# A change to a kernel

A Trainium2 kernel in raw Bass. Each change is traced through the code before it is run; then its result is given, and at the end why.

## The inputs

From the reference program:

~~~python
D_MODEL = 1024
BATCH = 1
SEQ = 512
DEPTH = 2
CHUNK = 64
Q_BLOCK = 128
DSA_Q_BLOCK = 64
ROPE_THETA = 10000.0
HEAD_DIM = 64
LN_EPS = 1e-5
DIFF_HEADS = 4
DIFF_V_DIM = 2 * HEAD_DIM
DSA_HEADS = 8
IDX_HEADS = 4
DSA_TOPK_MAX = 256
IDX_W_SCALE = (IDX_HEADS * HEAD_DIM) ** -0.5
FOX_HEADS = 8
N_BRANCH = 3
BRANCH_WIDTH = 512
N_EXPERTS = 32
N_GROUPS = 4
EXPERTS_PER_GROUP = N_EXPERTS // N_GROUPS
TOP_K = 2
D_EXPERT = 512
MOE_BLOCK = 128
DEEPNORM_ALPHA = (2 * DEPTH) ** 0.25
DEEPNORM_BETA = (8 * DEPTH) ** -0.25
DIFF_QK_WIDTH = DIFF_HEADS * 2 * HEAD_DIM
DIFF_V_WIDTH = DIFF_HEADS * DIFF_V_DIM
DSA_WIDTH = DSA_HEADS * HEAD_DIM
IDX_Q_WIDTH = IDX_HEADS * HEAD_DIM
FOX_WIDTH = FOX_HEADS * HEAD_DIM
IN_SPLITS = (DIFF_QK_WIDTH, DIFF_QK_WIDTH, DIFF_V_WIDTH,
             DSA_WIDTH, DSA_WIDTH, DSA_WIDTH,
             IDX_Q_WIDTH, HEAD_DIM, IDX_HEADS,
             FOX_WIDTH, FOX_WIDTH, FOX_WIDTH, FOX_HEADS,
             N_BRANCH * D_MODEL)
def setup_inputs(seed: int = 0) -> dict:
    key = jax.random.key(seed)
    ks = jax.random.split(key, 20)
    def nrm(k, shape, scale):
        return jax.random.normal(k, shape, jnp.float32) * scale
    x = nrm(ks[0], (BATCH, SEQ, D_MODEL), 1.0)
    offset = jax.random.randint(ks[1], (BATCH, 1), 0, SEQ, dtype=jnp.int32)
    positions = offset + jnp.arange(SEQ, dtype=jnp.int32)[None, :]
    return {
        'x': x,
        'positions': positions,
        'ln_in_g': 1.0 + nrm(ks[2], (D_MODEL,), 0.02),
        'ln_in_b': nrm(ks[3], (D_MODEL,), 0.02),
        'w_in': nrm(ks[4], (DEPTH, D_MODEL, IN_WIDTH), D_MODEL ** -0.5),
        'b_forget': 3.0 + nrm(ks[5], (DEPTH, FOX_HEADS), 0.5),
        'diff_lam': nrm(ks[6], (DEPTH, 4, HEAD_DIM), 0.1),
        'diff_norm_g': 1.0 + nrm(ks[7], (DEPTH, DIFF_V_DIM), 0.02),
        'w_br': nrm(ks[8], (DEPTH, N_BRANCH, BRANCH_WIDTH, D_MODEL),
                    BRANCH_WIDTH ** -0.5 * DEEPNORM_BETA),
        'w_o': nrm(ks[9], (DEPTH, D_MODEL, D_MODEL), D_MODEL ** -0.5 * DEEPNORM_BETA),
        'ln1_g': 1.0 + nrm(ks[10], (DEPTH, D_MODEL), 0.02),
        'ln1_b': nrm(ks[11], (DEPTH, D_MODEL), 0.02),
        'w_router': nrm(ks[12], (D_MODEL, N_EXPERTS), D_MODEL ** -0.5),
        'b_router': nrm(ks[13], (N_EXPERTS,), 0.01),
        'w_gate': nrm(ks[14], (DEPTH, N_EXPERTS, D_MODEL, D_EXPERT), D_MODEL ** -0.5),
        'w_up': nrm(ks[15], (DEPTH, N_EXPERTS, D_MODEL, D_EXPERT), D_MODEL ** -0.5),
        'w_down': nrm(ks[16], (DEPTH, N_EXPERTS, D_EXPERT, D_MODEL),
                      D_EXPERT ** -0.5 * DEEPNORM_BETA),
        'ln2_g': 1.0 + nrm(ks[17], (DEPTH, D_MODEL), 0.02),
        'ln2_b': nrm(ks[18], (DEPTH, D_MODEL), 0.02),
    }
def setup_inputs(seed=0):
    import zlib
    import numpy as np
    out = dict(_drawn_inputs(seed))
    spreads = {}
    factors = {'diff_norm_g': 3.552}
    for name, (base, spread) in spreads.items():
        noise = np.random.default_rng([zlib.crc32(name.encode()), seed]).standard_normal(out[name].shape)
        drawn = base * np.exp(spread * noise) if base else spread * noise
        out[name] = __import__('jax').numpy.asarray(drawn.astype(out[name].dtype))
    for name, factor in factors.items():
        out[name] = (out[name] * factor).astype(out[name].dtype)
    return out
~~~

## The kernel

This version passes the check below. Parts that the changes do not touch are left out, as marked.

~~~python
import math
from contextlib import ExitStack
import numpy as np
import concourse.bass as bass
from concourse import mybir
ALU = mybir.AluOpType
ACT = mybir.ActivationFunctionType
AX = mybir.AxisListType
F32 = mybir.dt.float32
BF16 = mybir.dt.bfloat16
I32 = mybir.dt.int32
F32R = mybir.dt.float32r
# ... lines 13 to 15 left out
NT = T // P
D = 1024
KD = D // P
DEPTH = 2
# ... lines 20 to 23 left out
ALPHA = (2 * DEPTH) ** 0.25
# ... lines 25 to 49 left out
NTURN = NEXP // EPT
# ... lines 51 to 63 left out
UNIT = PIECE // 4
MAGIC = 12582912.0
PI_LO = 3.1415925
C1, C2 = 6.28125, 0.0019350051879882812
C3 = 2 * math.pi - C1 - C2
class Signal:
    def __init__(self, book, name, sem, turns=NTURN):
        self.book, self.sem, self.turns = book, sem, turns
# ... lines 72 to 75 left out
    def tick(self, key=None, by=1):
        s = self.book.scope
        self.n[s] += by
        if key is not None:
            self.marks[key] = (s, self.n[s])
        return by
# ... lines 82 to 95 left out
    def at(self, key, l=0, i=NTURN - 1):
        s, n = self.marks.get(key, ("pre", 0))
        return self.value(s, n, l, i)
# ... lines 99 to 113 left out
        self.read = read
def trunk(nc, book, ins, out):
# ... lines 116 to 121 left out
    with ExitStack() as ctx:
        def sb(name, shape, dt=F32):
            return ctx.enter_context(nc.sbuf_tensor(name, shape, dt))
        def signal(name, turns=NTURN):
            return Signal(book, name, ctx.enter_context(nc.semaphore(name)), turns)
        ps = ctx.enter_context(nc.psum_tensor("ps", [P, 8, 512], F32))
        bank = [Bank(book, b, ps[:, b, :], ctx.enter_context(nc.semaphore(f"bank{b}_full")),
                     ctx.enter_context(nc.semaphore(f"bank{b}_read"))) for b in range(8)]
# ... lines 130 to 142 left out
        ident = cf[:, 0:P]
# ... lines 144 to 160 left out
        norm_g = sb("norm_g", [P, P])
        iw = sb("iw", [P, NT, IDX_H])
        small = sb("small", [P, 36])
        stats = sb("stats", [P, NT, 2, 6])
        moments = sb("moments", [P, NT, 2])
# ... lines 166 to 199 left out
        ln_params = {key: (scr[:, at:at + D], scr[:, at + D:at + 2 * D]) for key, at in ln_at.items()}
# ... lines 201 to 221 left out
        both = scr[:, RT + 816:RT + 880].bitcast(BF16).rearrange("p (t e) -> p t e", e=NEXP)
# ... lines 223 to 256 left out
        x_land = [signal(f"x_land{t}") for t in range(NT)]
# ... lines 258 to 269 left out
        dve_seq = signal("dve_seq")
# ... lines 271 to 298 left out
        h_back = signal("h_back")
        first_ready = signal("first_ready")
        rows_written = signal("rows_written")
        xin_land = [signal(f"xin_land{n}") for n in range(2)]
        y_stored = [signal(f"y_stored{n}") for n in range(2)]
        ysb_free = [signal(f"ysb_free{n}") for n in range(2)]
# ... lines 305 to 310 stand in the diff
        over_w = signal("over_w")
        over_col = signal("over_col")
        over_x = signal("over_x")
# ... lines 314 to 327 left out
        in_slot = {name: n % MRING for n, name in enumerate(pieces)}
# ... lines 329 to 393 left out
        with nc.Block() as block:
            def over_load(sp, one, j, b):
# ... lines 396 to 398 left out
                for s, w in enumerate((w_gate, w_up, w_down)):
                    src = w[one, bass.ds(e, 1)].rearrange("o q p c -> p (o q c)")
                    sp.dma_start(ring[:, s, :], src).then_inc(over_w.sem, over_w.tick(by=16))
# ... lines 402 to 405 left out
            def alone(eng):
                eng.sem_inc(idle, 1)
# ... lines 408 to 424 left out
            def _(sp):
                book.scope = "pre"
                def index_weights(one, key):
                    s = in_slot["idx"]
                    for src, dst in ((w_in[one, :, COL["iq"]:COL["iw"]], idx_cols[:, :, 0:320]),
                                     (w_in[one, :, COL["ik"]:COL["iw"] + 32], idx_cols[:, :, 320:416]),
                                     (w_in[one, :, COL["ff"]:COL["ff"] + 8], idx_cols[:, :, 416:424])):
                        sp.dma_start(dst, src.rearrange("o (k p) c -> p (o k) c", p=P)).then_inc(
# ... lines 433 to 437 left out
                for t in range(NT):
                    sp.dma_start(h[:, t, :], x[0, tok(t), :]).then_inc(x_land[t].sem, x_land[t].tick("x", 16))
                for src, dst in ((ln_in_g, ln_params["ln0"][0]), (ln_in_b, ln_params["ln0"][1])):
                    sp.dma_start(dst, src.partition_broadcast(P)).then_inc(ln0_land.sem, ln0_land.tick("ln0", 16))
                index_weights(slice(0, 1), "idx pre")
                for src, dst in ((c_bf16, cb[:, :]),
                                 (w_router.rearrange("(k p) e -> p k e", p=P), wr[:, :].rearrange("p (k e) -> p k e", e=NEXP)),
                                 (b_router.partition_broadcast(P), br[:, :])):
                    sp.dma_start(dst, src).then_inc(const_land.sem, const_land.tick("all", 16))
                count_blocks(sp)
                with sp.Fori(0, DEPTH) as l:
# ... lines 449 to 460 left out
                    for n, name in enumerate(pieces):
# ... lines 462 to 464 left out
                        if n == MRING:
                            sp.wait_ge(h_ready.sem, h_ready.start(l))
                            alone(sp)
                            for src, dst in (
# ... lines 469 to 473 left out
                                sp.dma_start(dst, src).then_inc(small_land.sem, small_land.tick("all", 16))
# ... lines 475 to 484 left out
                        for src, dst in parts:
                            sp.dma_start(dst, src).then_inc(land[s].sem, land[s].tick(name, 16))
                    def expert_piece(n, key, cuts=1):
                        e, m = PIECES[n]
                        s, e = expert_slot(e, m), slice(e, e + 1)
                        src = (w_gate, w_up, w_down)[m][one, e].rearrange("o q p c -> p (o q c)")
                        for q in range(cuts):
                            part = slice(q * PIECE // cuts, (q + 1) * PIECE // cuts)
                            sp.dma_start(slots[s][:, part], src[:, part]).then_inc(land[s].sem, land[s].tick(key, 16))
# ... lines 494 to 523 left out
                    for q in range(4):
                        cut = slice(q * UNIT, (q + 1) * UNIT)
                        for w, s in ((w_gate, gate_s), (w_up, up_s)):
                            sp.dma_start(s[:, cut], w[one, last].rearrange("o q p c -> p (o q c)")[:, cut]).then_inc(
                                last_gu[q].sem, last_gu[q].tick("gu", 16))
                    used(piece_ahead(3 * EPT - 1))
                    for q in range(4):
                        cut = slice(q * UNIT, (q + 1) * UNIT)
                        sp.dma_start(down_s[:, cut], w_down[one, last].rearrange("o q p c -> p (o q c)")[:, cut]).then_inc(
                            last_down[q].sem, last_down[q].tick("down", 16))
                    used(LN_LAST)
                    for src, dst in zip((ln2_g, ln2_b), ln_params["ln2"]):
                        sp.dma_start(dst, src[one, :].rearrange("o c -> (o c)").partition_broadcast(P)).then_inc(
                            ln2_land.sem, ln2_land.tick("ln2", 16))
                    used(H_LAST)
                    sp.dma_start(h[:, :, :], h_rows.rearrange("(t p a) c -> p t (a c)", p=P, a=2)).then_inc(
                        h_back.sem, h_back.tick("h", 16))
# ... lines 541 to 556 left out
                for t in range(NT):
                    sp.wait_ge(h_ready.sem, h_ready.at(("ln2", t), DEPTH - 1))
# ... lines 559 to 563 left out
            def _(pe):
                mm = nc.tensor.matmul
                turn = {"pj": 0}
                def free(b, l=0, i=0):
                    pe.wait_ge(bank[b].read, bank[b].full.now(l, i))
                def filled(ins, b, key):
                    book.where[key] = b
                    ins.then_inc(bank[b].full.sem, bank[b].full.tick(key))
                def in_sbuf(b, key, l=0, i=NTURN - 1):
                    pe.wait_ge(bank[b].read, bank[b].full.at(key, l, i))
                def transpose_tile(key, t, l=0):
                    pe.wait_ge(h_ready.sem, h_ready.at((key, t), l))
                    for half in range(2):
                        b = 2 * (t % 2) + half
                        free(b, l)
                        for k in range(4):
                            kd = 4 * half + k
                            ins = nc.tensor.transpose(bank[b].t[:, k * P:(k + 1) * P],
                                                      h[:, t, kd * P:(kd + 1) * P], ident)
                        filled(ins, b, (key, t, half))
                def transpose_h(key, l=0):
                    for t in range(NT):
                        transpose_tile(key, t, l)
                        for _ in range((0, 0, 2, 4)[t]):
                            mm(bank[6].t, ident, h[:, t, 0:512], start=True, stop=True)
                def split_product(out, a, b, first, last):
                    mm(out, a[0], b[1], start=first, stop=False)
                    mm(out, a[1], b[0], start=False, stop=False)
                    return mm(out, a[0], b[0], start=False, stop=last)
                def unit(name, q, l):
                    pe.wait_ge(lo_ready.sem, lo_ready.start(l) if unit_no[name, q] < 2 else lo_ready.at((name, q), l))
                    parts = [unit_part(part, name, q) for part in (w_hi, w_lo)]
                    return lambda k, c=slice(None): [part[:, k, c] for part in parts]
                def hT(k, c=slice(None)):
                    return hT_hi[:, k, c], hT_lo[:, k, c]
                def project(key, l, name, q, b=None):
                    if b is None:
# ... lines 601 to 603 left out
                    free(b, l)
# ... lines 605 to 607 left out
                def projected(keys, l, name, first=0):
                    for n, key in enumerate(keys):
# ... lines 610 to 797 left out
                def route(l):
# ... lines 799 to 822 left out
                    pe.wait_ge(dve_seq.sem, dve_seq.at("places", l))
# ... lines 824 to 864 left out
                def expert_turn(l, i):
# ... lines 866 to 887 left out
                    for e in range(EPT):
# ... lines 889 to 893 left out
                        in_sbuf(2 + 2 * n, ("gu", e), l, i)
                        free(3 + 2 * n, l, i)
# ... lines 896 to 898 left out
                        free(6 + n, l, i)
                        in_sbuf(3 + 2 * n, ("ht", e), l, i)
# ... lines 901 to 903 left out
                def over_block(l, j, b):
# ... lines 905 to 910 left out
                    pe.wait_ge(over_h.sem, over_h.value("over", 1, 0, b))
                    alone(pe)
                    turn_hidden(0, 3).then_inc(over_ht.sem, over_ht.tick())
# ... lines 914 to 929 stand in the diff
                transpose_h("ln0")
                pe.wait_ge(const_land.sem, const_land.at("all"))
                for b in range(4, 8):
                    pe.sem_inc(bank[b].full.sem, bank[b].full.tick())
                    pe.sem_inc(bank[b].read, 1)
                pe.sem_inc(over_y.sem, over_y.tick())
                count_blocks(pe)
                with pe.Fori(0, DEPTH) as l:
                    book.scope = "layer"
                    for b in range(4):
                        pe.wait_ge(bank[b].read, bank[b].full.now(l))
# ... lines 941 to 949 left out
                        book.scope = "pair"
                        expert_turn(l, i)
                    book.scope = "tail"
# ... lines 953 to 959 stand in the diff
            @block.scalar
            def _(act):
                rope_n = [0]
                split = [0]
                def filled(b, key, l=0, i=NTURN - 1):
                    act.wait_ge(bank[b].full.sem, bank[b].full.at(key, l, i))
                def in_sbuf(b, key, l=0, i=NTURN - 1):
                    act.wait_ge(bank[b].read, bank[b].full.at(key, l, i))
                def copy(dst, b, src, scale=1.0):
                    nc.scalar.activation(dst, src, ACT.Copy, scale=scale).then_inc(bank[b].read, 1)
                def take_hT(key, l=0, tiles=range(NT)):
                    for t in tiles:
                        for half in range(2):
                            b = 2 * (t % 2) + half
                            filled(b, (key, t, half), l)
                            nc.scalar.activation(hT_hi[:, 4 * half:4 * half + 4, tok(t)], bank[b].t.rearrange(
                                "p (k c) -> p k c", c=P), ACT.Copy).then_inc(hT_hi_ready.sem,
                                                                            hT_hi_ready.tick((key, t, half)))
# ... lines 978 to 987 left out
                def split_first(when, l=0):
                    s = in_slot["idx"]
                    for q in range(2):
                        act.wait_ge(land[s].sem, land[s].at("idx " + when, l))
                        nc.scalar.activation(unit_part(w_hi, "idx", q), raw_unit("idx", q), ACT.Copy).then_inc(
                            hi_ready.sem, hi_ready.tick((when, q)))
                def take_z(key, l, scale=1.0, after=None):
# ... lines 995 to 1005 left out
                    ins.then_inc(bank[b].read, 1)
# ... lines 1007 to 1043 left out
                def attention(br, l):
                    first = unit_no[br + "g0", 0]
                    for n in range(NSTEP + 4):
                        if n < NSTEP:
# ... lines 1048 to 1052 left out
                            for j in range(2):
                                b = 2 * (n % 2) + j
                                nc.scalar.activation(pbuf[:, n % 2, j, 0:W], bank[b].t[:, 0:W], ACT.Exp,
                                                     bias=neg_max[n % 2][:, j:j + 1],
                                                     accum_out=psum_row[n % 2][:, j:j + 1]).then_inc(bank[b].read, 1)
# ... lines 1058 to 1083 left out
                def gates(br, l):
                    first = unit_no[br + "g0", 0]
                    in_sbuf(6, ("g", br, KD - 1), l)
# ... lines 1087 to 1092 left out
                def output_parts(l):
# ... lines 1094 to 1099 left out
                    for c in range(KD):
                        act.wait_ge(y_summed.sem, y_summed.at(c, l))
                        nc.scalar.activation(y_hi[:, c, :], y_sum, ACT.Copy).then_inc(
                            y_rounded.sem, y_rounded.tick(c))
                        if c + 1 < KD:
# ... lines 1105 to 1118 stand in the diff
                    rope_n[0] = 0
                    act.wait_ge(h_ready.sem, h_ready.start(l))
                    split[0] = 2
                    for n, key in enumerate(("iq0", "iq1", "ik")):
# ... lines 1123 to 1127 left out
                    for t in range(1, NT):
                        for hd in range(IDX_H):
                            filled(hd, ("logit", t, hd), l)
                            if m >= 2:
                                act.wait_ge(dve_seq.sem, dve_seq.at(("weighed", m - 2), l))
                            nc.scalar.activation(relu[m % 2][:, 0:width(t)], bank[hd].t[:, 0:width(t)],
                                                 ACT.Relu).then_inc(bank[hd].read, 1)
# ... lines 1135 to 1140 left out
                    for t in range(NT):
# ... lines 1142 to 1146 left out
                        if t == NT - 2:
# ... lines 1148 to 1151 left out
                            nc.scalar.activation(aff[:, 0:NT - 1, :], bank[6].t[:, 0:(NT - 1) * NEXP].rearrange(
                                "p (t e) -> p t e", e=NEXP), ACT.Sigmoid).then_inc(bank[6].read, 1)
# ... lines 1154 to 1191 left out
            def _(dve):
                V = nc.vector
                split = [0]
                def link(ins, l=0, i=NTURN - 1, key=None):
                    ins.then_inc(dve_seq.sem, dve_seq.tick(key))
                    dve.wait_ge(dve_seq.sem, dve_seq.now(l, i))
                def filled(b, key, l=0, i=NTURN - 1):
                    dve.wait_ge(bank[b].full.sem, bank[b].full.at(key, l, i))
                def in_sbuf(b, key, l=0, i=NTURN - 1):
                    dve.wait_ge(bank[b].read, bank[b].full.at(key, l, i))
                def split_to(last, l):
                    while split[0] <= unit_no[last]:
                        name, q = units[split[0]]
                        dve.wait_ge(hi_ready.sem, hi_ready.at((name, q), l))
                        V.tensor_tensor(unit_part(w_lo, name, q), raw_unit(name, q),
                                        unit_part(w_hi, name, q).bitcast(F32), ALU.subtract).then_inc(
                            lo_ready.sem, lo_ready.tick((name, q)))
                        split[0] += 1
                def take_hT(key, t, l):
                    for half in range(2):
                        b = 2 * (t % 2) + half
                        dst = slice(4 * half, 4 * half + 4), tok(t)
                        dve.wait_ge(hT_hi_ready.sem, hT_hi_ready.at((key, t, half), l))
                        V.tensor_tensor(hT_lo[:, dst[0], dst[1]], bank[b].t.rearrange("p (k c) -> p k c", c=P),
                                        hT_hi[:, dst[0], dst[1]].bitcast(F32), ALU.subtract).then_inc(bank[b].read, 1)
                def split_first(when, l=0):
                    for q in range(2):
                        dve.wait_ge(hi_ready.sem, hi_ready.at((when, q), l))
# ... lines 1220 to 1228 stand in the diff
                    V.bn_aggr(moments[:, t, :], stats[:, t, :, :]).then_inc(dve_seq.sem, dve_seq.tick())
                    dve.wait_ge(dve_seq.sem, dve_seq.now(l))
                    alone(dve)
                    V.tensor_scalar(lameps[:, t:t + 1], moments[:, t, 1:2], EPS, None, ALU.add).then_inc(
                        moments_ready.sem, moments_ready.tick((key, t)))
                def normalise(key, t, l):
# ... lines 1235 to 1242 stand in the diff
                def mixer_norm(l):
                    for t in range(NT):
                        mixer_half(t, 0, l)
                        half_stats(t, 0)
                    for t in range(NT):
                        mixer_half(t, 1, l)
# ... lines 1249 to 1272 stand in the diff
                    V.tensor_tensor(r1, z[r % 2], cos, ALU.mult).then_inc(dve_seq.sem, dve_seq.tick())
                    in_sbuf(zb, src_key, l)
                    link(V.tensor_tensor(r2, z_turned[r % 2], sin, ALU.mult), l)
                    V.tensor_tensor(dst, r1, r2, ALU.add).then_inc(roped.sem, roped.tick(("n", r)))
                    roped.marks[key] = roped.marks[("n", r)]
                    dve.wait_ge(roped.sem, roped.now(l))
                def index_scores(l):
                    m = 0
                    for t in range(1, NT):
                        W = width(t)
                        for hd in range(IDX_H):
                            in_sbuf(hd, ("logit", t, hd), l)
# ... lines 1285 to 1287 left out
                            else:
                                ins = V.scalar_tensor_tensor(score[t], relu[m % 2][:, 0:W], w1, score[t], ALU.mult,
                                                             ALU.add)
                            link(ins, l, key=("weighed", m))
                            m += 1
                        link(V.tensor_tensor(score[t][:, t * P:W], score[t][:, t * P:W], chunk_mask, ALU.add), l)
# ... lines 1294 to 1321 left out
                def lambdas(l):
                    dve.wait_ge(lam_exp.sem, lam_exp.at("lam", l))
                    link(V.tensor_tensor(lamw[:, 6:7], lamw[:, 5:6], lamw[:, 4:5], ALU.subtract), l)
                    V.tensor_tensor(neg_lam, lamw[:, 6:7], laminit[:, 0:1], ALU.subtract).then_inc(
                        dve_seq.sem, dve_seq.tick())
                    link(V.tensor_scalar(norm_g[:, :], norm_g[:, :], laminit[:, 1:2], None, ALU.mult), l)
                def attention(br, l):
# ... lines 1329 to 1336 left out
                    def normalise(n):
                        W = width(tile_of(n))
                        b = 2 * (n % 2)
                        r = rcp[n % 2]
                        pb = [pbuf[:, n % 2, j, 0:W] for j in range(2)]
                        in_sbuf(b, ("score", br, n, 0), l)
                        in_sbuf(b + 1, ("score", br, n, 1), l)
                        link(V.reciprocal(r, psum_row[n % 2]), l)
                        if br == "d":
                            link(V.tensor_tensor(rcl[n % 2], r[:, 1:2], neg_lam, ALU.mult), l)
                            link(V.tensor_scalar(pb[1], pb[1], rcl[n % 2], None, ALU.mult), l)
                            V.scalar_tensor_tensor(pb[0], pb[0], r[:, 0:1], pb[1], ALU.mult, ALU.add).then_inc(
                                p_ready.sem, p_ready.tick((br, n)))
                        else:
                            for j in range(2):
                                V.tensor_scalar(pb[j], pb[j], r[:, j:j + 1], None, ALU.mult).then_inc(
                                    p_ready.sem, p_ready.tick((br, n)))
                    def take_probs(n):
# ... lines 1355 to 1358 left out
                        V.tensor_copy(ptb[:, n % 2, 512:512 + W], bank[5].t[:, 0:W]).then_inc(bank[5].read, 1)
                    def head_norm(n):
# ... lines 1361 to 1363 left out
                        V.scalar_tensor_tensor(onorm[n % 2], bank[b].t[:, 0:P], rms[n % 2], norm_g[:, :], ALU.mult,
                                               ALU.mult).then_inc(bank[b].read, 1)
# ... lines 1366 to 1376 left out
                def last_sum(br, l):
                    def low(c):
                        dve.wait_ge(y_rounded.sem, y_rounded.at(c, l))
                        V.tensor_tensor(y_lo[:, c, :], y_sum, y_hi[:, c, :].bitcast(F32),
                                        ALU.subtract).then_inc(y_ready.sem, y_ready.tick(("y", c)))
                    def low_weight(half, k):
                        dve.wait_ge(wo_rounded.sem, wo_rounded.at((half, k), l))
                        V.tensor_tensor(wo_lo(half, k), wo_raw(half, k), wo_hi(half, k).bitcast(F32),
                                        ALU.subtract).then_inc(wo_ready.sem, wo_ready.tick((half, k)))
                    for c in range(KD):
# ... lines 1387 to 1389 left out
                        V.tensor_tensor(last_prod, gate[:, c, :], bank[b].t, ALU.mult).then_inc(bank[b].read, 1)
# ... lines 1391 to 1394 left out
                        V.tensor_tensor(y_sum, yT[:, c, :], last_prod, ALU.add).then_inc(
# ... lines 1396 to 1401 left out
                def gated_sum(br, l):
                    first = unit_no[br + "g0", 0]
                    for c in range(KD):
# ... lines 1405 to 1410 left out
                        V.tensor_tensor(dst, gate[:, c, :], bank[b].t, ALU.mult).then_inc(bank[b].read, 1)
                        in_sbuf(b, ("br", br, c), l)
                        if br != BRANCHES[0]:
                            V.tensor_tensor(yT[:, c, :], yT[:, c, :], prod, ALU.add).then_inc(
# ... lines 1415 to 1418 left out
                def mixer_half(t, half, l):
                    filled(4 + t, ("m", t, half), l)
                    hh = h[:, t, half * 512:(half + 1) * 512]
                    V.scalar_tensor_tensor(hh, hh, ALPHA, bank[4 + t].t, ALU.mult, ALU.add).then_inc(
                        bank[4 + t].read, 1)
                    in_sbuf(4 + t, ("m", t, half), l)
                def route(l):
                    L = lambda ins: link(ins, l)
                    def N(ins):
                        ins.then_inc(dve_seq.sem, dve_seq.tick())
                    N(V.memset(gsc[:, :, :], NEG))
                    def choose(a, b):
# ... lines 1431 to 1436 left out
                        dve.wait_ge(dve_seq.sem, dve_seq.now(l))
# ... lines 1438 to 1442 left out
                        dve.wait_ge(dve_seq.sem, dve_seq.now(l))
# ... lines 1444 to 1446 left out
                        dve.wait_ge(dve_seq.sem, dve_seq.now(l))
# ... lines 1448 to 1454 left out
                        dve.wait_ge(dve_seq.sem, dve_seq.now(l))
# ... lines 1456 to 1458 left out
                        dve.wait_ge(dve_seq.sem, dve_seq.now(l))
# ... lines 1460 to 1462 left out
                        V.tensor_tensor(both[:, a:b], hot[:, 0, a:b], hot[:, 1, a:b], ALU.add).then_inc(
# ... lines 1464 to 1479 left out
                    V.tensor_scalar(ovc, bank[5].t[:, P:P + NEXP], -0.5 - 0.5 * C, 1.0 / C, ALU.add, ALU.mult).then_inc(
                        bank[5].read, 1)
                    dve.wait_ge(dve_seq.sem, dve_seq.now(l))
# ... lines 1483 to 1485 left out
                    V.scalar_tensor_tensor(first_idx, bank[4].t[:, 0:1], half_less, first_empty, ALU.add, ALU.add).then_inc(
# ... lines 1487 to 1514 left out
                    dve_seq.tick("places", 0)
                    L(V.tensor_tensor(pick2, hot, aff.unsqueeze(1).to_broadcast([P, 2, NT, NEXP]), ALU.mult))
                    L(V.tensor_reduce(wts, pick2, AX.X, ALU.add))
                    L(V.tensor_tensor(wsum[:, 0, :], wts[:, 0, :], wts[:, 1, :], ALU.add))
                    L(V.reciprocal(wsum[:, 1, :], wsum[:, 0, :]))
                    N(V.tensor_tensor(wts_keep[:, :, :], wts, wsum[:, 1:2, :].to_broadcast([P, 2, NT]), ALU.mult))
                def schedule(l):
                    L = lambda ins: link(ins, l)
                    def N(ins):
                        ins.then_inc(dve_seq.sem, dve_seq.tick())
                    L(V.tensor_tensor(ovt, cum[0:1, :].unsqueeze(1).to_broadcast([1, NOV, NEXP]),
                                      iota_c[0:1, 0:NOV].unsqueeze(2).to_broadcast([1, NOV, NEXP]), ALU.is_le))
                    L(V.tensor_reduce(schedf[:, 1:1 + NOV], ovt, AX.X, ALU.add))
# ... lines 1528 to 1533 stand in the diff
                    V.tensor_scalar(empty, at, 0.0, 1e6, ALU.is_equal, ALU.mult).then_inc(dve_seq.sem, dve_seq.tick())
                    link(V.tensor_scalar(second, at, 2.0 * T + 0.5, -2.0 * T, ALU.is_gt, ALU.mult), l)
                    V.scalar_tensor_tensor(y_at, at, half_less, empty, ALU.add, ALU.add).then_inc(bank[5].read, 1)
                    in_sbuf(5, "places", l)
                    V.tensor_tensor(x_idx, y_at, second, ALU.add).then_inc(index_ready.sem, index_ready.tick("x"))
                    V.tensor_copy(y_idx, y_at).then_inc(index_ready.sem, index_ready.tick("y"))
                def diagonals(l):
                    filled(6 + (EPT - 1) % 2, ("y", EPT - 1), l)
                    alone(dve)
                    for t in range(NT):
# ... lines 1544 to 1557 stand in the diff
                count_blocks(dve)
                with dve.Fori(0, DEPTH) as l:
                    book.scope = "layer"
                    split[0] = 2
                    for r, (key, dst) in enumerate((("iq0", iqT[:, 0, :]), ("iq1", iqT[:, 1, :]), ("ik", ikT))):
# ... lines 1563 to 1570 left out
                    V.tensor_scalar(ffx, bank[b_iw].t[FFT:FFT + 8, :], b_f[FFT:FFT + 8, 0:1], None, ALU.add).then_inc(
                        bank[b_iw].read, 1)
                    filled(6, "iw", l)
                    V.tensor_copy(iw[:, :, :], bank[6].t[:, 0:NT * IDX_H].rearrange("p (t c) -> p t c", c=IDX_H)).then_inc(
                        bank[6].read, 1)
                    in_sbuf(6, "iw", l)
                    index_scores(l)
                    for m in range(12):
                        split_to(units[unit_no["fq", 2] + m], l)
                        if m == 0:
# ... lines 1581 to 1583 left out
                            V.tensor_reduce(lamw[:, 2:4], pairs[:, :, 0, :], AX.X, ALU.add).then_inc(
# ... lines 1585 to 1606 left out
                    def rows(e, i=0):
                        n = e % 2
                        filled(n, ("x", e), l, i)
                        V.tensor_copy(xT[n], bank[n].t.rearrange("p (k c) -> p k c", c=C)).then_inc(bank[n].read, 1)
# ... lines 1611 to 1613 left out
                    with dve.Fori(0, NTURN) as i:
                        book.scope = "pair"
                        def hidden(e):
# ... lines 1617 to 1619 left out
                            V.tensor_tensor(hid[n], act_g[n], bank[b].t[C:2 * C, :], ALU.mult).then_inc(bank[b].read, 1)
# ... lines 1621 to 1637 left out
                    def over_block(j, b):
# ... lines 1639 to 1645 left out
                        V.tensor_copy(hidT[0], bank[3].t[:, 0:FE * C].rearrange("p (k c) -> p k c", c=C)).then_inc(
                            over_hT.sem, over_hT.tick())
                        dve.wait_ge(over_y.sem, over_y.value("over", 1, 0, b))
# ... lines 1649 to 1656 stand in the diff
                def inverse_roots(key, l=0):
                    for t in range(NT):
                        inverse_root(key, t, l)
                def inverse_root(key, t, l):
                        pool.wait_ge(moments_ready.sem, moments_ready.at((key, t), l))
                        alone(pool)
                        G.tensor_tensor(rstd[:, t:t + 1], lameps[:, t:t + 1], m_half, ALU.pow).then_inc(
                            rstd_ready.sem, rstd_ready.tick((key, t)))
                def norm_params(key, g, b, l):
                    for src, dst in zip((g, b), ln_params[key]):
                        pool.dma_start(dst, src[bass.ds(l, 1), :].rearrange("o c -> (o c)").partition_broadcast(P)
# ... lines 1668 to 1672 left out
                def gather_rows(n, sig, key=None, idx=None):
                    pool.indirect_dma_start(
                        out=xin[n], out_offset=None, in_=h_rows,
                        in_offset=bass.IndirectOffsetOnAxis(ap=x_now[n] if idx is None else idx, axis=0),
                        bounds_check=2 * T - 1, oob_is_err=False).then_inc(sig.sem, sig.tick(key, 16))
                def scatter_rows(n, sig, key=None, idx=None):
                    pool.indirect_dma_start(
                        out=y_halves, out_offset=bass.IndirectOffsetOnAxis(ap=y_now[n] if idx is None else idx, axis=0),
                        in_=ysb[n], in_offset=None,
                        bounds_check=4 * T - 1, oob_is_err=False).then_inc(sig.sem, sig.tick(key, 16))
                book.scope = "pre"
# ... lines 1684 to 1694 left out
                angle(G.tensor_copy(angle_s, turns.bitcast(I32)))
                pool.wait_ge(cf_land.sem, cf_land.at("all"))
                alone(pool)
# ... lines 1698 to 1716 stand in the diff
                with pool.Fori(0, DEPTH) as l:
                    book.scope = "layer"
                    for n in range(NSTEP):
                        pool.wait_ge(ssq_ready.sem, ssq_ready.at(n, l))
                        alone(pool)
                        G.tensor_scalar(rms_t[n % 2], ssq[n % 2], 1.0 / P, EPS, ALU.mult, ALU.add).then_inc(
# ... lines 1723 to 1732 left out
                    for t in range(NT):
                        inverse_root("ln1", t, l)
# ... lines 1735 to 1740 left out
                    pool.wait_ge(bank[4].read, bank[4].full.at("first", l))
# ... lines 1742 to 1746 left out
                    with pool.Fori(0, NTURN) as i:
# ... lines 1748 to 1753 left out
                        def store(e):
                            n = e % 2
                            pool.wait_ge(bank[6 + n].read, bank[6 + n].full.at(("y", e), l, i))
# ... lines 1757 to 1831 left out
~~~

## The check

Each version is built for the chip and then run in the instruction-level simulator with its race detector on. The run must end, and the outputs must be finite and agree with the reference within bounds. A version can fail by a data race, a semaphore race, a deadlock, NaN or inf, wrong values, a read of memory that it has not written, or a refusal by the build. The simulator fills memory that was never written with NaN and refuses most reads of bytes that still belong to an earlier tile.

## Change 1, to the kernel above

~~~diff
--- before.py
+++ after.py
@@ -305,6 +305,7 @@
         got_land = [[signal(f"got_land{t}{k}") for k in range(2)] for t in range(NT)]
         weigh_ready = signal("weigh_ready")
         sched_ready = signal("sched_ready")
+        alpha_ready = signal("alpha_ready")
         silu_ready = signal("silu_ready")
         last_gu = [signal(f"last_gu{q}") for q in range(4)]
         last_down = [signal(f"last_down{q}") for q in range(4)]
@@ -914,16 +915,23 @@
                     pe.wait_ge(over_hT.sem, over_hT.value("over", 1, 0, b))
                     down(0, 2, 6).then_inc(over_y.sem, over_y.tick())
                     pe.wait_ge(over_ye.sem, over_ye.value("over", 1, 0, b))
+                def residual(t, l):
+                    pe.wait_ge(alpha_ready.sem, alpha_ready.at("alpha", l))
+                    pe.wait_ge(h_back.sem, h_back.at("h", l))
+                    alone(pe)
+                    for half in range(2):
+                        b = 4 + 2 * (t % 2) + half
+                        free(b, l)
+                        mm(bank[b].t, norm_g[:, :], h[:, t, half * 512:(half + 1) * 512], start=True, stop=False)
                 def returned(t, l):
                     pe.wait_ge(weigh_ready.sem, weigh_ready.at("diagonals", l))
                     alone(pe)
                     for half in range(2):
                         b = 4 + 2 * (t % 2) + half
-                        free(b, l)
                         for k in range(2):
                             pe.wait_ge(got_land[t][k].sem, got_land[t][k].at("y", l))
                             ins = mm(bank[b].t, weigh[:, 2 * t + k, :], got[t][k][:, half * 512:(half + 1) * 512],
-                                     start=(k == 0), stop=(k == 1))
+                                     start=False, stop=(k == 1))
                         filled(ins, b, ("c", t, half))
                 book.scope = "pre"
                 pe.wait_ge(cf_land.sem, cf_land.at("all"))
@@ -953,7 +961,11 @@
                     for b in range(8):
                         pe.wait_ge(bank[b].read, bank[b].full.now(l))
                     overflow(pe, l, lambda j, b: over_block(l, j, b))
+                    for t in range(2):
+                        residual(t, l)
                     for t in range(NT):
+                        if t >= 2:
+                            residual(t, l)
                         returned(t, l)
                     with pe.If(l < DEPTH - 1):
                         transpose_h("ln2", l)
@@ -1105,14 +1117,15 @@
                             round_weight(0, c + 1)
                         round_weight(1, c)
                 book.scope = "pre"
+                take_hT("ln0", tiles=range(0, 2))
+                split_first("pre")
+                take_hT("ln0", tiles=range(2, NT))
                 act.wait_ge(angle_ready.sem, angle_ready.at("angles"))
                 for table, angle in ((cos, angle_c), (sin, angle_s)):
                     for q in range(2):
                         for g in range(2):
                             ins = nc.scalar.activation(table[half_rows(g), two(q)], angle[half_rows(q), :], ACT.Sin)
                 ins.then_inc(act_seq.sem, act_seq.tick("trig"))
-                split_first("pre")
-                take_hT("ln0")
                 count_blocks(act)
                 with act.Fori(0, DEPTH) as l:
                     book.scope = "layer"
@@ -1220,9 +1233,9 @@
                         V.tensor_tensor(unit_part(w_lo, "idx", q), raw_unit("idx", q),
                                         unit_part(w_hi, "idx", q).bitcast(F32), ALU.subtract).then_inc(
                             lo_ready.sem, lo_ready.tick((when, q)))
-                def half_stats(t, half):
-                    V.bn_stats(stats[:, t, half, :], h[:, t, half * 512:(half + 1) * 512]).then_inc(
-                        dve_seq.sem, dve_seq.tick())
+                def half_stats(t, half, src=None):
+                    V.bn_stats(stats[:, t, half, :], h[:, t, half * 512:(half + 1) * 512] if src is None else src
+                               ).then_inc(dve_seq.sem, dve_seq.tick())
                 def moments_done(key, t, l):
                     dve.wait_ge(dve_seq.sem, dve_seq.now(l))
                     alone(dve)
@@ -1235,8 +1248,16 @@
                     if t == 0:
                         landed = dict(ln0=ln0_land, ln1=ln_land, ln2=ln2_land)[key]
                         dve.wait_ge(landed.sem, landed.at(key, l))
-                    link(V.scalar_tensor_tensor(h[:, t, :], h[:, t, :], moments[:, t, 0:1], ln_params[key][0],
-                                                ALU.subtract, ALU.mult), l)
+                    if key == "ln2":
+                        for half in range(2):
+                            b, cut = 4 + 2 * (t % 2) + half, slice(half * 512, (half + 1) * 512)
+                            V.scalar_tensor_tensor(h[:, t, cut], bank[b].t, moments[:, t, 0:1], ln_params[key][0][:, cut],
+                                                   ALU.subtract, ALU.mult).then_inc(bank[b].read, 1)
+                        for half in range(2):
+                            in_sbuf(4 + 2 * (t % 2) + half, ("c", t, half), l)
+                    else:
+                        link(V.scalar_tensor_tensor(h[:, t, :], h[:, t, :], moments[:, t, 0:1], ln_params[key][0],
+                                                    ALU.subtract, ALU.mult), l)
                     dve.wait_ge(rstd_ready.sem, rstd_ready.at((key, t), l))
                     V.scalar_tensor_tensor(h[:, t, :], h[:, t, :], rstd[:, t:t + 1], ln_params[key][1],
                                            ALU.mult, ALU.add).then_inc(h_ready.sem, h_ready.tick((key, t)))
@@ -1249,24 +1270,34 @@
                         half_stats(t, 1)
                         moments_done("ln1", t, l)
                         normalise("ln1", t, l)
-                def layer_norm(key, l, source):
+                def input_norm():
+                    for t in range(NT):
+                        dve.wait_ge(x_land[t].sem, x_land[t].at("x"))
+                        for half in range(2):
+                            half_stats(t, half)
+                        moments_done("ln0", t, 0)
+                    for t in range(NT + 1):
+                        if t < NT:
+                            normalise("ln0", t, 0)
+                        if t == NT:
+                            split_first("pre")
+                        if t >= 1:
+                            take_hT("ln0", t - 1, 0)
+                def returned_norm(l):
                     for t in range(NT + 2):
                         if t < NT:
                             for half in range(2):
-                                source(t, half)
-                                half_stats(t, half)
-                            moments_done(key, t, l)
+                                b = 4 + 2 * (t % 2) + half
+                                filled(b, ("c", t, half), l)
+                                half_stats(t, half, bank[b].t)
+                            moments_done("ln2", t, l)
                         if 1 <= t < NT + 1:
-                            normalise(key, t - 1, l)
-                        if t > 1 and key == "ln0":
-                            if t == NT + 1:
-                                split_first("pre")
-                            take_hT(key, t - 2, l)
-                        elif t > 1:
+                            normalise("ln2", t - 1, l)
+                        if t > 1:
                             with dve.If(l < DEPTH - 1):
                                 if t == NT + 1:
                                     split_first("next", l)
-                                take_hT(key, t - 2, l)
+                                take_hT("ln2", t - 2, l)
                 def rope(r, key, src_key, dst, l):
                     zb = book.where.get(src_key, 0)
                     dve.wait_ge(z_ready.sem, z_ready.at(r, l))
@@ -1528,6 +1559,8 @@
                     L(V.tensor_scalar(schedf[:, 1:1 + NOV], schedf[:, 1:1 + NOV], float(NEXP - 1), None, ALU.min))
                     L(V.tensor_copy(schedf[:, 0:1], cum[0:1, NEXP - 1:NEXP]))
                     V.tensor_copy(sched[:, :], schedf).then_inc(sched_ready.sem, sched_ready.tick("sched"))
+                    V.tensor_scalar(norm_g[:, :], ident, ALPHA, None, ALU.mult).then_inc(
+                        alpha_ready.sem, alpha_ready.tick("alpha"))
                 def indices(l):
                     filled(5, "places", l)
                     at = bank[5].t[:, 0:NBLK]
@@ -1544,14 +1577,8 @@
                         for k in range(2):
                             ins = V.tensor_scalar(weigh[:, 2 * t + k, :], ident, wts_keep[:, k, t:t + 1], None, ALU.mult)
                     ins.then_inc(weigh_ready.sem, weigh_ready.tick("diagonals"))
-                def returned_half(t, half, l):
-                    b = 4 + 2 * (t % 2) + half
-                    filled(b, ("c", t, half), l)
-                    hh = h[:, t, half * 512:(half + 1) * 512]
-                    V.scalar_tensor_tensor(hh, hh, ALPHA, bank[b].t, ALU.mult, ALU.add).then_inc(bank[b].read, 1)
-                    in_sbuf(b, ("c", t, half), l)
                 book.scope = "pre"
-                layer_norm("ln0", 0, lambda t, half: dve.wait_ge(x_land[t].sem, x_land[t].at("x")))
+                input_norm()
                 dve.wait_ge(act_seq.sem, act_seq.at("trig"))
                 dve.wait_ge(const_land.sem, const_land.at("all"))
                 dve.wait_ge(pool_seq.sem, pool_seq.at("zeros"))
@@ -1649,8 +1676,7 @@
                         V.tensor_copy(ysb[0], bank[6].t).then_inc(over_ye.sem, over_ye.tick())
                     overflow(dve, l, over_block)
                     diagonals(l)
-                    dve.wait_ge(h_back.sem, h_back.at("h", l))
-                    layer_norm("ln2", l, lambda t, half: returned_half(t, half, l))
+                    returned_norm(l)
             @block.gpsimd
             def _(pool):
                 G = nc.gpsimd
@@ -1698,19 +1724,17 @@
                 angle(G.tensor_scalar(angle_s, angle_s, inv_freq, None, ALU.mult))
                 angle(G.tensor_scalar(turns, angle_s, 1 / (2 * math.pi), MAGIC, ALU.mult, ALU.add))
                 angle(G.tensor_scalar(turns, turns, MAGIC, None, ALU.subtract))
-                for c in (C1, C2, C3):
+                inverse_root("ln0", 0, 0)
+                for t, c in enumerate((C1, C2, C3)):
                     angle(G.tensor_scalar(angle_c, turns, -c, None, ALU.mult))
+                    inverse_root("ln0", t + 1, 0)
                     angle(G.tensor_tensor(angle_s, angle_s, angle_c, ALU.add))
-                inverse_root("ln0", 0, 0)
                 angle(G.tensor_scalar(angle_c, angle_s, math.pi / 2, None, ALU.add))
                 angle(G.tensor_scalar(turns, angle_c, math.pi, -2 * math.pi, ALU.is_gt, ALU.mult))
-                inverse_root("ln0", 1, 0)
                 angle(G.tensor_tensor(angle_c, angle_c, turns, ALU.add))
                 angle(G.tensor_scalar(angle_c, angle_c, -PI_LO, PI_LO, ALU.max, ALU.min))
                 G.tensor_scalar(angle_s, angle_s, -PI_LO, PI_LO, ALU.max, ALU.min).then_inc(
                     angle_ready.sem, angle_ready.tick("angles"))
-                for t in range(2, NT):
-                    inverse_root("ln0", t, 0)
                 pool.wait_ge(const_land.sem, const_land.at("all"))
                 alone(pool)
                 count_blocks(pool)
~~~

### Trace

1. The diff, hunk by hunk.
 - A new semaphore `alpha_ready`.
 - PE: new `residual(t, l)` multiplies `norm_g` by `h` into bank `4 + 2 * (t % 2) + half` with `start=True, stop=False`. `returned` loses `free` and accumulates with `start=False`.
 - PE tail: `residual(0)` and `residual(1)` come first, then `residual(t)` before `returned(t)` for t = 2, 3.
 - Scalar preamble: `take_hT` tiles 0-1, `split_first`, tiles 2-3, then the Sin tables.
 - DVE: `half_stats` takes a source. `normalise("ln2")` reads the bank and increments `bank[b].read`. `layer_norm` becomes `input_norm` and `returned_norm`.
 - DVE `schedule`: `norm_g` is overwritten with `ident * ALPHA`. `returned_half` and the DVE `h_back` wait go.
 - Pool preamble: `inverse_root("ln0", t)` moves earlier among the angle steps.

2. Semaphore and operands. `alpha_ready` is ticked once per layer under "alpha" by DVE, and PE waits `alpha_ready.at("alpha", l)`. `norm_g` is [128,128] F32 in SBUF and `h` slices are 512 wide, so one output fills one 2 KiB bank. The kernel already issues `mm(bank[6].t, ident, h[:, t, 0:512], ...)` with the same shapes. These operands are legal.

3. Who else holds `norm_g`? `head_norm` reads it on DVE during attention and increments `bank[b].read`; `schedule` follows much later on the same engine, past many waits. The next layer's load of small tensors on SP sits behind `sp.wait_ge(h_ready.sem, h_ready.start(l))`. That value includes `("ln2", 3)` of the previous layer, which follows the `("c", 3, half)` fills, which follow `residual(3)` on PE. The Trainium skill's TensorE page states that matmuls complete in program order, so the fill covers the residual read. Closed.

4. Is `h` ready and safe without DVE's `h_back` wait? PE waits `h_back.at("h", l)` in `residual`. DVE writes `h[:, t, cut]` only after `filled(b, ("c", t, half), l)` for both halves, so the reload and both residual reads precede the write. Closed.

5. Accumulation. For t = 0, bank 4: `residual` clears the bits with `start=True` and writes; the k = 0 and k = 1 matmuls with `start=False` add. The Trainium skill's PSUM page says a `first_mm` clears only its own bank and quadrants. t = 0 and 1 use banks 4,5 and 6,7, so the two groups open at once do not disturb each other. The sum is ALPHA·h plus both expert terms, as before.

6. Deadlock over banks 4-7? `residual(2)` waits for reads of 4 and 5, made by `normalise("ln2", 0)` in DVE trip t = 1, which needs `("c", 1)`; PE has issued `returned(1)` by then. `residual(3)` needs `normalise(1)` in trip t = 2, which needs `("c", 2)`, already issued. `take_hT("ln2", 0)` comes after that normalise, so PE can reach the transposes. No cycle. Each fill has one read increment per bank: `bn_stats` increments only `dve_seq`, and `normalise` increments `read` once.

7. The preamble order. DVE computes moments for all four tiles before any normalise, so Pool's waits in `inverse_root` need nothing from later Pool steps. Scalar's `split_first` needs only the "idx pre" load. `take_hT("ln0", 0)` frees banks 0 and 1 for tile 2, and the DVE wait on "trig" comes after `input_norm`. Scalar reaches Sin after tile 3, whose banks 2 and 3 are freed by DVE's `take_hT(1)`. No cycle. What the preamble buffers alias is in left-out lines and stays unjudged.

8. The bank's lifetime has grown: it is now read until `normalise`, one trip later than before. Who else writes banks 4-7 in the tail? After the `returned` loop, PE runs `transpose_h("ln2", l)` under `pe.If(l < DEPTH - 1)`, taken at l = 0. Its line `for _ in range((0, 0, 2, 4)[t])` issues `mm(bank[6].t, ident, h[:, t, 0:512], start=True, stop=True)` with no `free(6)`: two for t = 2, four for t = 3. Bank 6 is `4 + 2 * 1 + 0`, the home of `("c", 3, 0)`.

9. What orders those two matmuls after the last read of bank 6? Before them `transpose_tile("ln2", 2)` waits `h_ready.at(("ln2", 2), l)` and `free` on banks 0 and 1. DVE trips in `returned_norm`:
 - t = 2: stats of tile 2, `normalise(1)`, `take_hT(0)`.
 - t = 3: stats of tile 3 from banks 6 and 7, moments, `normalise(2)`, which ticks `("ln2", 2)`, then `take_hT(1)`.
 - t = 4: `normalise(3)`, which reads bank 6 through `V.scalar_tensor_tensor(h[:, t, cut], bank[b].t, ...)`.

 The wait on `("ln2", 2)` covers the stats read of trip 3 but not the read of trip 4. Before the change, `returned_half(3, ...)` consumed bank 6 in trip 3, with `in_sbuf`, ahead of the tick `("ln2", 2)`.

10. Does another wait close it? The bank 0 and 1 reads come from `take_hT(0)`, in trip 2, too early. DVE's `normalise(3)` waits `rstd_ready` for tile 3, which depends on moments and Pool, not on PE's matmuls. `take_hT(1)` waits for tile 1's transposes, which precede the bank 6 matmuls on PE. In neither direction is there an order. The matmul with `start=True` may overwrite `("c", 3, 0)` before it is read, or collide with the read; the PSUM page names a TensorE write against a VectorE read on one bank and quadrant as a collision that hardware does not arbitrate. The t = 3 matmuls wait for `("ln2", 3)`, which follows the read, so they are safe.

11. Weighing. The accumulation, the `norm_g` reuse and the `h` reload are ordered. The unordered pair is the t = 2 warming matmuls into bank 6 against `normalise("ln2", 3)`, in layer 0 on every run. Overwritten values would be the consequence, but the race detector should report the missing order first. The forecast is a data race on bank 6.

Verdict before the run: it fails with a data race (chance of passing: 4 in 100).

### Result

The version failed with a data race.

~~~text
PsumBankConflict: PSUM bank conflict (core 0): PE WRITE(ps) and the earlier DVE READ(ps) both use PSUM bank 6, partitions 0-31, and nothing orders them: the earlier instruction is DVE instruction #864 and engine PE is only synchronized with DVE instructions through #861.
Prior Instruction I-12821 : DVE TensorScalarPtr out=[dt.float32@h_set+3072:[[4096, 128], [1, 512]]] in=[dt.float32@ps_set+3072:[[4096, 128], [1, 512]], dt.float32@moments_set+6:[[8, 128], [1, 1]], dt.float32@scr_set+4096:[[18176, 128], [1, 512]]] op0=AluOpType.subtract reverse0=False op1=AluOpType.mult reverse1=False apply_transpose=False is_tensor_scalar_addr=False is_scalar_tensor_tensor=True is_tensor_tensor_scan=False negate_second_output=False  update:S[bank6_read]++1
Current Instruction I-7212 :  PE Matmult out=[dt.float32@ps_set+3072:[[4096, 128], [1, 512]]] in=[dt.float32@h_set+2048:[[4096, 128], [1, 512]], dt.float32@cf_set:[[268, 128], [1, 128]]] start_tensor_calc=True stop_tensor_calc=True tile_size=(128, 128) tile_position=(0, 0) 
~~~

## Trying a fix

Steps 8 to 10 found it: Current I-7212 is a t = 2 warming matmul; Prior I-12821, DVE #864, is `normalise("ln2", 3)` reading bank 6, beyond #861. Aiming at bank 4 suffices: `("c", 2, 0)` is read before `("ln2", 2)`, which PE awaits, so no new wait is needed.

~~~diff
--- before.py
+++ after.py
@@ -587,5 +587,5 @@
                         transpose_tile(key, t, l)
                         for _ in range((0, 0, 2, 4)[t]):
-                            mm(bank[6].t, ident, h[:, t, 0:512], start=True, stop=True)
+                            mm(bank[4].t, ident, h[:, t, 0:512], start=True, stop=True)
                 def split_product(out, a, b, first, last):
                     mm(out, a[0], b[1], start=first, stop=False)
~~~

Bank 4 last holds `("c", 2, 0)`. `normalise("ln2", 2)` passes `in_sbuf` on it before ticking `("ln2", 2)`, and PE waits for that tick before any warming matmul. No semaphore count changes and no wait is added, so no new deadlock arises. In the preamble bank 4 has no printed reader. The remaining risk is a left-out use of bank 4, or an unseen fault in the reordered preamble buffers. Chance of passing: 86 in 100.

The patched version passed the check.

The pass confirms that `bank[4].t` closes the reported pair; the patched version was not run on a chip. The patch cures the fault: both warming matmuls at t = 2 now follow the last read of their bank, with no wait added and no part of the change given up. A `free(6, l)` ahead of the warming loop at t = 2 alone would be another mend, but would hold them until `normalise("ln2", 3)` has read. Left-out uses of bank 4 stay unseen, and no run tested the change's other hunks alone.

## Why change 1 failed

The deciding rule, in the message and on the Trainium skill's PSUM page, is that two engines on one bank and quadrant must be ordered. Before the change, `returned_half(3, ...)` drained bank 6 ahead of the tick `("ln2", 2)`, and that protected the unguarded warming matmuls. The page records a hardware error and wrong data for such a collision, so a chip is exposed to harm (not run).

The trace in hindsight. The forecast was right. Steps 8 to 10 decided it, and the message and the pass of the patched version bear them out. Step 3 rested on unprinted lines: the definition of `h_ready.start` and the SP load of the small tensors. Step 7 left the preamble aliasing open. The patched version keeps the residual accumulation, the `norm_g` reuse and the new preamble order, so these doubts are settled for the simulator only.

To carry over. When a change makes a later instruction the last reader of a PSUM bank, check every other writer of that bank, dummy matmuls without their own wait included, against the event that used to imply the bank was drained.
